# A change to a kernel

A Trainium2 kernel in raw Bass for eight cores. Each change is traced through the code before it is run; then its result is given, and at the end why.

## The inputs

From the reference program:

~~~python
D_MODEL = 1024
BATCH = 8
SEQ = 2048
DEPTH = 1
DEC_BATCH = 128
DEC_SEQ = 4
PAST_LEN = 16384
PAGE_SIZE = 128
D_MIX = D_MODEL
D_POOL = D_MIX // 2
D_CONV = D_MIX - D_POOL
POOL_WINDOWS = (2, 4, 8, 16)
N_POOL_GROUPS = len(POOL_WINDOWS)
POOL_GC = D_POOL // N_POOL_GROUPS
POOL_BUF = max(POOL_WINDOWS) - 1
N_CONV_HEADS = 8
CONV_HEAD_DIM = D_CONV // N_CONV_HEADS
CONV_W = 3
D_FF = 2816
D_IN_PROJ = D_POOL + 3 * D_CONV
RMS_EPS = 1e-6
kernel_name = 'hybrid_pool_shortconv_convffn_step'
def setup_inputs(seed: int = 0) -> dict:
    key = jax.random.key(seed)
    ks = jax.random.split(key, 24)
    f32 = jnp.float32
    nrm = lambda k, s, sc: jax.random.normal(k, s, f32) * sc
    return {
        'x_prompt': nrm(ks[0], (BATCH, SEQ, D_MODEL), 1.0),
        'x_sample': nrm(ks[1], (DEC_BATCH, DEC_SEQ, D_MODEL), 1.0),
        'state_pool': nrm(ks[2], (DEPTH, DEC_BATCH, POOL_BUF, D_POOL), 1.0),
        'state_conv': nrm(ks[3], (DEPTH, DEC_BATCH, CONV_W - 1, D_CONV), 1.0),
        'state_ffn': nrm(ks[4], (DEPTH, DEC_BATCH, CONV_W - 1, 2 * D_FF), 1.0),
        'c_prompt': nrm(ks[5], (BATCH, D_MODEL), 1.0),
        'c_sample': nrm(ks[6], (DEC_BATCH, D_MODEL), 1.0),
        'w_ada': nrm(ks[7], (DEPTH, D_MODEL, 6 * D_MODEL), 0.02),
        'b_ada': nrm(ks[8], (DEPTH, 6 * D_MODEL), 0.02),
        'g_pre_mix': 1.0 + nrm(ks[9], (DEPTH, D_MODEL), 0.05),
        'g_post_mix': 1.0 + nrm(ks[10], (DEPTH, D_MODEL), 0.05),
        'g_pre_ffn': 1.0 + nrm(ks[11], (DEPTH, D_MODEL), 0.05),
        'g_post_ffn': 1.0 + nrm(ks[12], (DEPTH, D_MODEL), 0.05),
        'w_in': nrm(ks[13], (DEPTH, D_MODEL, D_IN_PROJ), D_MODEL ** -0.5),
        'pool_w': nrm(ks[14], (DEPTH, N_POOL_GROUPS, POOL_GC, POOL_GC), POOL_GC ** -0.5),
        'pool_scale': 1.0 + nrm(ks[15], (DEPTH, D_POOL), 0.1),
        'conv_w': nrm(ks[16], (DEPTH, CONV_W, D_CONV), CONV_W ** -0.5),
        'w_out': nrm(ks[17], (DEPTH, D_MIX, D_MODEL), D_MIX ** -0.5),
        'ffn_w_up': nrm(ks[18], (DEPTH, D_MODEL, 2 * D_FF), D_MODEL ** -0.5),
        'ffn_conv_w': nrm(ks[19], (DEPTH, CONV_W, 2 * D_FF), CONV_W ** -0.5),
        'ffn_w_down': nrm(ks[20], (DEPTH, D_FF, D_MODEL), D_FF ** -0.5),
    }
~~~

## The kernel

This version passes the check below. Parts that the changes do not touch are left out, as marked.

~~~python
import numpy as np
from contextlib import ExitStack
import concourse.bass as bass
import concourse.mybir as mybir
from concourse.bass_utils import run_bass_kernel_spmd
F32 = mybir.dt.float32
BF16 = mybir.dt.bfloat16
AF = mybir.ActivationFunctionType
ALU = mybir.AluOpType
NCORES = 8
D = 1024
KC = 8
T = 2048
NS = 16
DS = 4
TS = NS * DS
# ... lines 17 to 21 left out
WIN = (2, 4, 8, 16)
PB = 15
NV = 196
V_GPRE = 0
V_GFFN = 8
V_BADA = 16
V_PSC = 48
# ... lines 29 to 34 left out
class Region:
# ... lines 36 to 40 left out
    def alias(self, olds):
        for o in olds:
            if o.w is not None:
                self.r.append(o.w)
            self.r.extend(o.r)
# ... lines 46 to 50 left out
class Op:
    __slots__ = ("eng", "fn", "deps", "order", "sig", "need", "dma", "sem", "n", "idx", "cost", "nbytes", "start", "fin")
# ... lines 53 to 59 left out
        self.eng = eng
# ... lines 61 to 67 left out
    def activation(self, out=None, in_=None, func=None, bias=None, scale=None, accum_out=None):
        self.us += 0.2 + 0.0008 * _free(in_) + (0.2 if accum_out is not None else 0.0) + (0.1 if scale is not None else 0.0)
# ... lines 70 to 79 left out
    def tensor_scalar(self, out, a, s1, s2, op0, op1=None):
        self._vec(out, 0.17, 0.0006)
# ... lines 82 to 93 left out
class Sched:
# ... lines 95 to 102 left out
        o.eng = eng
# ... lines 104 to 136 left out
    def op(self, eng, fn, reads=(), writes=(), deps=()):
        return self._mk(eng, fn, reads, writes, deps)
    def dma(self, eng, fn, sem, n, reads=(), writes=(), deps=()):
# ... lines 140 to 221 left out
    def emit(self, eng, e):
        waited = {}
        for o in self.ops[eng]:
# ... lines 225 to 229 left out
            for s, v in need.items():
                if waited.get(s, 0) < v:
# ... lines 232 to 247 left out
def mm_group(out_ap, lhs_list, rhs_list):
    def fn(e):
        n = len(lhs_list)
        inst = None
        for i in range(n):
            inst = e.matmul(out_ap, lhs_list[i], rhs_list[i], start=(i == 0), stop=(i == n - 1))
        return inst
    return fn
def mm_part(out_ap, lhs_list, rhs_list, first, last):
    def fn(e):
        n = len(lhs_list)
        inst = None
        for i in range(n):
            inst = e.matmul(out_ap, lhs_list[i], rhs_list[i], start=(first and i == 0), stop=(last and i == n - 1))
        return inst
    return fn
def tr_group(outs, ins, ident):
    def fn(e):
        inst = None
        for o, i in zip(outs, ins):
            inst = e.transpose(o, i, ident)
        return inst
    return fn
def build_program():
# ... lines 272 to 286 left out
    pw_d = din("pool_w", [128, 512])
# ... lines 288 to 300 left out
    arena = es.enter_context(nc.sbuf_tensor("arena", [128, ARENA_BYTES // 2], BF16))
    cur = [0]
    place = {}
    def alloc(shape, dtype):
        esz = 4 if dtype == F32 else 2
        n = 1
        for s in shape[1:]:
            n *= s
        off = cur[0]
        cur[0] += (n * esz + 31) // 32 * 32
        assert cur[0] <= ARENA_BYTES, ("SBUF arena overflow", cur[0])
        ap = arena[:, off // 2: off // 2 + n * esz // 2]
        if dtype == F32:
            ap = ap.bitcast(F32)
        if len(shape) == 3:
            ap = ap.rearrange("p (a b) -> p a b", b=shape[2])
        elif len(shape) == 4:
            ap = ap.rearrange("p (a b c) -> p a b c", b=shape[2], c=shape[3])
        if shape[0] < 128:
            ap = ap[0:shape[0]]
        place[id(ap)] = (off, off + n * esz)
        return ap
    def overlap(lo, hi, olds):
        return [r for ap, regs in olds if place[id(ap)][0] < hi and lo < place[id(ap)][1] for r in regs]
    VECS = alloc([128, NV], F32)
    VD = alloc([128, 16], F32)
    CTS = alloc([128, KC, 18], F32)
    SC = alloc([128, KC, 18], BF16)
    G18 = alloc([18, D], F32)
    G1T = alloc([128, KC, 17], F32)
    S1T = alloc([128, KC, 17], F32)
# ... lines 332 to 335 left out
    INVC = alloc([128, 4, 16], F32)
# ... lines 337 to 352 left out
    h2a_off = cur[0]
    H2A = alloc([128, KC, 1024], BF16)
    end = cur[0]
    cur[0] = h2a_off
    ROWB1 = alloc([128, D], F32)
    ROWG1 = alloc([128, D], F32)
    assert cur[0] <= end
    cur[0] = end
    win_off = cur[0]
    WINP = alloc([128, KC, 512], BF16)
# ... lines 363 to 369 stand in the diff
    TT_ = [alloc([128, VW], F32) for _ in range(2)]
    SBW = NS * (PB + DS)
    TP = [alloc([128, SBW], F32) for _ in range(2)]
    QB = [alloc([128, 514], F32) for _ in range(4)]
    XC = alloc([128, 512], F32)
    ACC = alloc([128, 512], F32)
    VS = alloc([128, 4, NS, PB + DS], F32)
    QS = alloc([128, 4, NS, 2 + DS], F32)
    XCS = alloc([128, TS], F32)
    ACCS = alloc([128, TS], F32)
    XN1 = [alloc([128, D], BF16) for _ in range(4)]
    x_end = max(cur[0], x_off + 4 * 4096 + NPAIR * 2 * (1024 + TS))
# ... lines 382 to 386 left out
    PADA = [alloc([128, KC, 256], BF16) for _ in range(8)]
    assert cur[0] <= y_end
    cur[0] = y_end
    BYS = alloc([128, KC, TS], BF16)
    GT1P = alloc([128, D], F32)
    GT1S = alloc([128, D], F32)
    XN2 = [alloc([128, D], BF16) for _ in range(4)]
    p1_end = cur[0]
    XNS = QB[0].bitcast(BF16)[:, 0:D]
    G2COLS = 1024 + TS
# ... lines 397 to 401 left out
    TSB = [alloc([128, 4, TS], F32) for _ in range(2)]
# ... lines 403 to 421 left out
    PS = es.enter_context(nc.psum_tensor("ps", [128, 8, 512], F32))
    def psb(b):
        return PS[:, b, :].bitcast(BF16)
# ... lines 425 to 427 left out
    K = Sched()
    R = Region
    r_ps = [R("ps%d" % i) for i in range(8)]
# ... lines 431 to 436 left out
    r_tmp = R("tmp")
    r_vecs, r_vd, r_sc, r_idb, r_invc, r_eps = [R(n) for n in
                                                             ("vecs", "vd", "sc", "idb", "invc", "eps")]
    r_g1, r_s1, r_g2, r_s2 = R("g1"), R("s1"), R("g2"), R("s2")
    r_gt1, r_gt = R("gt1"), R("gt")
# ... lines 442 to 450 left out
    def release_xt(i):
        assert i not in xt_free
        xt_free.append(i)
# ... lines 454 to 477 left out
    def dma1(eng, out_ap, in_ap, reads=(), writes=(), sem=None, deps=()):
        return K.dma(eng, lambda e: [e.dma_start(out=out_ap, in_=in_ap)], sem if sem is not None else next_misc(), 1,
                     reads=reads, writes=writes, deps=deps)
    def flat(ap):
        return ap.rearrange("p k n -> p (k n)")
    def ring_load(src):
        i = ring_i[0] % RING_N
        ring_i[0] += 1
        dma1("pool", flat(RING[i]), src, writes=[r_ring[i]], sem=s_ring[i])
        return i
    def tile_rows(t):
        return (t * 128, 128) if t < 16 else (T, TS)
    ST_SS1, ST_RS1, ST_SSM, ST_RSM, ST_SS2, ST_RS2, ST_SSF, ST_RSF = range(8)
    r_stat = [[R("stat%d_%d" % (k, t)) for t in range(17)] for k in range(8)]
    def rms_act(src_ap, rows, k_ss, k_rs, t, src_regs, junk, r_junk):
        K.op("act", lambda e: e.activation(out=junk, in_=src_ap, func=AF.Square, accum_out=STAT[0:rows, k_ss, t:t + 1]),
             reads=src_regs, writes=[r_stat[k_ss][t], r_junk])
        K.op("act", lambda e: e.activation(out=STAT[0:rows, k_rs, t:t + 1], in_=STAT[0:rows, k_ss, t:t + 1],
                                           func=AF.Sqrt, bias=EPSB[0:rows, :], scale=1.0 / D),
# ... lines 497 to 500 left out
    def load_x(t, src_d, reads=(), deps=(), eng="sp"):
        r0, rows = tile_rows(t)
        xi = next_xt()
        dma1(eng, XT[xi][0:rows, :], src_d[r0:r0 + rows, :], reads=reads, writes=[r_xt[xi]], sem=s_xt[xi] if eng == "sp" else None, deps=deps)
        return xi
    dma1("sp", CTS, cT_d.rearrange("(kc p) s -> p kc s", p=128), writes=[r_sc])
    dma1("sp", IDF, ident_d, writes=[r_tmp])
    dma1("sp", VECS, vecs_d, writes=[r_vecs])
    r_poolw = R("poolw")
    r_win = [R("win%d" % i) for i in range(5)]
    r_wout = [R("wout%d" % i) for i in range(2)]
    r_xn1 = [R("xn1_%d" % i) for i in range(4)]
    r_xn2 = [R("xn2_%d" % i) for i in range(4)]
    r_xns = R("xns")
    xload = {}
    def h_load(t, eng="sp"):
        xload[t] = load_x(t, x_d, eng=eng)
    def h_buf(t):
        return (XN2[0], r_xn2[0]) if t == 16 else (XN1[t % 4], r_xn1[t % 4])
    def h_act(t):
        r0, rows = tile_rows(t)
        xi = xload[t]
        xn, r_xn = h_buf(t)
        rms_act(XT[xi][0:rows, :], rows, ST_SS1, ST_RS1, t, [r_xt[xi]], xn[0:rows, :], r_xn)
    def h_dve(t):
        r0, rows = tile_rows(t)
        xi = xload.pop(t)
        xn, r_xn = h_buf(t)
        rms_recip(rows, ST_RS1, t)
        K.op("dve", lambda e: e.tensor_scalar(xn[0:rows, :], XT[xi][0:rows, :], STAT[0:rows, ST_RS1, t:t + 1], None, ALU.mult),
             reads=[r_xt[xi], r_stat[ST_RS1][t]], writes=[r_xn])
        release_xt(xi)
    for t in range(4):
        h_load(t)
    ada = {}
    r_pada = [R("pada%d" % i) for i in range(8)]
    def ada_src(vec, p):
        k = vec * 4 + p
        if vec < 2:
            return wada1_d[k * 128:(k + 1) * 128, :]
        return wada2_d[(k - 8) * 256:(k - 7) * 256, :].rearrange("(a q) n -> q a n", q=128)
    def ada_load(vec, p, deps=()):
        i = ada_i[0] % 2
# ... lines 544 to 560 stand in the diff
        for g, w in enumerate(WIN):
            for t in range(w - 1):
                inst = e.memset(INVC[:, g, t:t + 1], 1.0 / (t + 1))
            inst = e.memset(INVC[:, g, w - 1:16], 1.0 / w)
        return inst
    K.op("dve", _invc, writes=[r_invc])
    K.op("act", lambda e: e.activation(out=SC, in_=CTS, func=AF.Silu), reads=[r_sc], writes=[r_sc])
    K.op("dve", lambda e: e.tensor_copy(IDB, IDF), reads=[r_tmp], writes=[r_idb])
    def _vd(e):
        e.tensor_scalar(VD[:, 0:8], VECS[:, V_BADA + 8:V_BADA + 16], 1.0, None, ALU.add)
# ... lines 571 to 582 stand in the diff
    r_tp = [R("tp%d" % i) for i in range(2)]
    r_xc, r_acc, r_xcs, r_accs = R("xc"), R("acc"), R("xcs"), R("accs")
    r_vs = [R("vs%d" % i) for i in range(4)]
    r_qs = [R("qs%d" % i) for i in range(4)]
    r_rows1, r_rows2 = R("rows1"), R("rows2")
    r_hb = [[R("hb%d_%d" % (i, k)) for k in range(4)] for i in range(2)]
    r_hs = R("hs")
    r_by = [[R("by%d_%d" % (c, k)) for k in range(KC)] for c in range(4)]
    r_bys = [R("bys%d" % k) for k in range(KC)]
    def _z(e):
        inst = None
        for g in range(4):
            inst = e.memset(VB[g][:, 0:16], 0.0)
        for j in range(4):
            inst = e.memset(QB[j][:, 0:2], 0.0)
        for i in range(2):
            inst = e.memset(TP[i], 0.0)
        return inst
    K.op("pool", _z, writes=r_vb + r_qb + r_tp)
# ... lines 602 to 617 stand in the diff
        outs, ins = [], []
        for kk in range(2):
            for tt in range(4):
                outs.append(psb(bank)[:, kk * 512 + tt * 128:kk * 512 + (tt + 1) * 128])
                ins.append(xns[tt][:, (2 * gi + kk) * 128:(2 * gi + kk + 1) * 128])
        K.op("pe", tr_group(outs, ins, IDB), reads=r_xns_ + [r_idb], writes=[r_ps[bank]])
    def h_ev(gi, bank, eng, GT, ST, r_mod, dst, c0, r_dst):
        def f(e):
            inst = None
            for kk in range(2):
                kc = 2 * gi + kk
                o_, i_ = dst[:, kc, c0:c0 + 512], psb(bank)[:, kk * 512:(kk + 1) * 512]
                if eng == "act":
                    inst = e.activation(out=o_, in_=i_, func=AF.Identity, bias=ST[:, kc, 0:1], scale=GT[:, kc, 0:1])
                else:
                    inst = e.tensor_scalar(o_, i_, GT[:, kc, 0:1], ST[:, kc, 0:1], ALU.mult, ALU.add)
            return inst
        K.op(eng, f, reads=[r_ps[bank]] + r_mod, writes=[r_dst])
    def samp_tr_ev(bank, xn, r_xn, GT, ST, r_mod, dst, c0, r_dst):
        K.op("pe", tr_group([psb(bank)[:, kc * 128:kc * 128 + TS] for kc in range(KC)],
                            [xn[0:TS, kc * 128:(kc + 1) * 128] for kc in range(KC)], IDB[0:TS, 0:TS]),
             reads=[r_xn, r_idb], writes=[r_ps[bank]])
        src = psb(bank).rearrange("p (k n) -> p k n", k=KC)[:, :, 0:TS].rearrange("p k (s r) -> p k s r", r=DS)
        o_ = dst[:, :, c0:c0 + TS].rearrange("p k (s r) -> p k s r", r=DS)
        chain(K, "dve", [lambda e: e.tensor_tensor(o_, src, GT[:, :, 1:17].unsqueeze(3).to_broadcast([128, KC, NS, DS]), ALU.mult),
                         lambda e: e.tensor_tensor(o_, o_, ST[:, :, 1:17].unsqueeze(3).to_broadcast([128, KC, NS, DS]), ALU.add)],
              [r_ps[bank]] + r_mod, [r_dst])
    def h_T(c, gi, bank, eng):
        h_tr(gi, bank, XN1, r_xn1)
        h_ev(gi, bank, eng, G1T, S1T, [r_g1, r_s1], HB[c % 2], 0, r_hb[c % 2][gi])
    def ada_piece(vec, p, bank, dst, r_dst, bcol, gcol):
        wt, r_wt = ada.pop((vec, p))
        def f(e):
            inst = None
            for q in range(2):
                for kc in range(KC):
                    inst = e.matmul(PS[:, bank, q * 18:(q + 1) * 18], wt[:, kc, q * 128:(q + 1) * 128], SC[:, kc, :],
                                    start=(kc == 0), stop=(kc == KC - 1))
            return inst
        op = K.op("pe", f, reads=[r_wt, r_sc], writes=[r_ps[bank]])
        src = PS[:, bank, 0:36].rearrange("p (q s) -> p q s", q=2)[:, :, 0:17]
        d = dst[:, 2 * p:2 * p + 2, :]
        b = (VD if gcol is not None else VECS)[:, bcol + 2 * p:bcol + 2 * p + 2].unsqueeze(2).to_broadcast([128, 2, 17])
        fns = [lambda e: e.tensor_tensor(d, src, b, ALU.add)]
        if gcol is not None:
            g_ = VECS[:, gcol + 2 * p:gcol + 2 * p + 2].unsqueeze(2).to_broadcast([128, 2, 17])
            fns.append(lambda e: e.tensor_tensor(d, d, g_, ALU.mult))
        chain(K, "dve", fns, [r_ps[bank], r_vd, r_vecs], [r_dst])
        return op
    def gate_piece(vec, p, bank, rowb, rowg, r_rows, dstP, dstS, r_dst):
        wt, r_wt = ada.pop((vec, p))
        sl = slice(p * 256, (p + 1) * 256)
        K.op("pe", mm_group(PS[0:18, bank, 0:256], [SC[:, kc, :] for kc in range(KC)], [wt[:, kc, :] for kc in range(KC)]),
             reads=[r_wt, r_sc], writes=[r_ps[bank]])
        chain(K, "dve", [lambda e: e.tensor_tensor(G18[:, sl], PS[0:18, bank, 0:256], rowb[0:18, sl], ALU.add),
                         lambda e: e.tensor_tensor(G18[:, sl], G18[:, sl], rowg[0:18, sl], ALU.mult)],
              [r_ps[bank], r_rows], [r_g18])
        if p == 3:
            scr = dout("scr%d" % vec, [18, D])
            r_scr = R("scr%d" % vec)
            out_ops.append(dma1("sp", scr, G18, reads=[r_g18], writes=[r_scr]))
# ... lines 679 to 696 stand in the diff
    def mm_seq(jobs):
        def f(e):
            inst = None
            for (o_, l_, r_, st, sp_) in jobs:
# ... lines 701 to 708 stand in the diff
                 writes=[r_wout[hb]])
# ... lines 710 to 733 stand in the diff
        for lev in range(g + 1, 0, -1):
            sh = 1 << (lev - 1)
            bounds.append((sh, max(cur_lo, sh)))
            cur_lo = max(cur_lo - sh, 0)
        bounds.reverse()
        srcb, rsrc = V, rV
        for n_, (sh, lo_) in enumerate(bounds):
            dstb, rdst = TT_[n_ % 2], r_tt[n_ % 2]
            K.op("dve", lambda e, dstb=dstb, srcb=srcb, lo_=lo_, sh=sh: e.tensor_tensor(
                dstb[:, lo_:528], srcb[:, lo_:528], srcb[:, lo_ - sh:528 - sh], ALU.add), reads=[rsrc], writes=[rdst])
            srcb, rsrc = dstb, rdst
        Sw, rSw = srcb, rsrc
        Dt, rD = BY[c % 3][:, g, :], r_by[c][g]
        fns = [lambda e: e.scalar_tensor_tensor(Dt, Sw[:, 16:528], 1.0 / w, V[:, 16:528], ALU.mult, ALU.subtract)]
        if c == 0:
# ... lines 749 to 757 stand in the diff
            vf = VS[:, g, :, :].rearrange("p s r -> p (s r)")
            ps3 = PS[:, sbank, 0:TS]
            K.op("act", lambda e: e.activation(out=v3[:, :, PB:PB + DS], in_=ps3.rearrange("p (s r) -> p s r", r=DS),
                                               func=AF.Copy), reads=[r_ps[sbank]], writes=[r_vs[g]])
            srcb, rsrc = vf, r_vs[g]
            for n_ in range(g + 1):
                sh = 1 << n_
                lo_ = sh
                dstb, rdst = TP[n_ % 2], r_tp[n_ % 2]
                K.op("dve", lambda e, dstb=dstb, srcb=srcb, lo_=lo_, sh=sh: e.tensor_tensor(
                    dstb[:, lo_:SBW], srcb[:, lo_:SBW], srcb[:, lo_ - sh:SBW - sh], ALU.add), reads=[rsrc], writes=[rdst])
                srcb, rsrc = dstb, rdst
            s3 = srcb.rearrange("p (s r) -> p s r", r=PB + DS)
# ... lines 771 to 777 stand in the diff
        for hb in range(2):
            op = K.op("pe", mm_group(PS[:, b + hb, :], [POOLW[:, g, :]], [WOUT[:, g, hb * 512:(hb + 1) * 512]]),
                      reads=[r_poolw, r_wout[0]], writes=[r_ps[b + hb]])
        K.op("act", lambda e: e.activation(out=WOUT[:, g, :], in_=PS[:, b:b + 2, :].rearrange("p a n -> p (a n)"), func=AF.Copy),
             reads=[r_ps[b], r_ps[b + 1]], writes=[r_wfold[g]])
    def V_item(c, j, samp):
        bx, bc, bb = 2, 3, 4
        sbank = misc_bank() if samp else None
        for n_, bk in enumerate((bx, bc, bb)):
            K.op("pe", mm_seq(proj(c, bk, WINJ[j], 128 * n_, sbank, 64 * n_)),
                 reads=[r_win[1 + j]] + r_hb[c % 2] + ([r_hs] if samp else []),
                 writes=[r_ps[bk]] + ([r_ps[sbank]] if samp else []))
        w0 = VECS[:, V_CW + 0 * 4 + j:V_CW + 0 * 4 + j + 1]
        w1 = VECS[:, V_CW + 1 * 4 + j:V_CW + 1 * 4 + j + 1]
        w2 = VECS[:, V_CW + 2 * 4 + j:V_CW + 2 * 4 + j + 1]
        Q, rQ = QB[j], r_qb[j]
        K.op("act", lambda e: e.activation(out=XC, in_=PS[:, bx, :], func=AF.Copy), reads=[r_ps[bx]], writes=[r_xc])
        K.op("dve", lambda e: e.tensor_tensor(Q[:, 2:514], PS[:, bc, :], XC, ALU.mult), reads=[r_ps[bc], r_xc], writes=[rQ])
        K.op("act", lambda e: e.activation(out=ACC, in_=Q[:, 2:514], func=AF.Copy, scale=w2), reads=[rQ, r_vecs], writes=[r_acc])
        K.op("dve", lambda e: e.scalar_tensor_tensor(ACC, Q[:, 1:513], w1, ACC, ALU.mult, ALU.add), reads=[rQ, r_vecs], writes=[r_acc])
        K.op("dve", lambda e: e.scalar_tensor_tensor(ACC, Q[:, 0:512], w0, ACC, ALU.mult, ALU.add), reads=[rQ, r_vecs], writes=[r_acc])
        K.op("dve", lambda e: e.tensor_tensor(BY[c % 3][:, 4 + j, :], ACC, PS[:, bb, :], ALU.mult),
             reads=[r_acc, r_ps[bb]], writes=[r_by[c][4 + j]])
        if c < 3:
            K.op("act", lambda e: e.activation(out=Q[:, 0:2], in_=Q[:, 512:514], func=AF.Copy), reads=[], writes=[rQ])
        else:
            K.op("pool", lambda e: e.tensor_copy(NPC[:, j, PB:PB + 2], Q[:, 512:514]), reads=[rQ], writes=[r_npc[4 + j]])
        if samp:
            sb = PS[:, sbank, 0:3 * TS]
            q3 = QS[:, j, :, :]
            a3 = ACCS.rearrange("p (s r) -> p s r", r=DS)
            K.op("act", lambda e: e.activation(out=XCS, in_=sb[:, 0:TS], func=AF.Copy), reads=[r_ps[sbank]], writes=[r_xcs])
            K.op("dve", lambda e: e.tensor_tensor(q3[:, :, 2:6], sb[:, TS:2 * TS].rearrange("p (s r) -> p s r", r=DS),
                                                  XCS.rearrange("p (s r) -> p s r", r=DS), ALU.mult),
                 reads=[r_ps[sbank], r_xcs], writes=[r_qs[j]])
            K.op("act", lambda e: e.activation(out=a3, in_=q3[:, :, 2:2 + DS], func=AF.Copy, scale=w2),
                 reads=[r_qs[j], r_vecs], writes=[r_accs])
            chain(K, "dve", [
                lambda e: e.scalar_tensor_tensor(a3, q3[:, :, 1:1 + DS], w1, a3, ALU.mult, ALU.add),
                lambda e: e.scalar_tensor_tensor(a3, q3[:, :, 0:DS], w0, a3, ALU.mult, ALU.add)], [r_qs[j], r_vecs], [r_accs])
            K.op("dve", lambda e: e.tensor_tensor(BYS[:, 4 + j, :], ACCS, sb[:, 2 * TS:3 * TS], ALU.mult),
                 reads=[r_accs, r_ps[sbank]], writes=[r_bys[4 + j]])
# ... lines 820 to 823 left out
    def post_b1(t, b, xi, k_ss, k_rs, GTt, r_gtt, final):
        r0, rows = tile_rows(t)
        psv = PS[0:rows, b:b + 2, :].rearrange("p a n -> p (a n)")
        rms_act(psv, rows, k_ss, k_rs, t, [r_ps[b], r_ps[b + 1]], TMP[0:rows, :], r_tmp)
        rms_recip(rows, k_rs, t)
        K.op("dve", lambda e: e.scalar_tensor_tensor(TMP[0:rows, :], psv, STAT[0:rows, k_rs, t:t + 1], GTt[0:rows, :],
                                                     ALU.mult, ALU.mult),
             reads=[r_ps[b], r_ps[b + 1], r_stat[k_rs][t], r_gtt], writes=[r_tmp])
        K.op("dve",
             lambda e: e.tensor_tensor(XT[xi][0:rows, :], TMP[0:rows, :], XT[xi][0:rows, :], ALU.add),
             reads=[r_tmp], writes=[r_xt[xi]])
        return dma1("sp", y_d[r0:r0 + rows, :], XT[xi][0:rows, :], reads=[r_xt[xi]], writes=[r_yd[t]], sem=s_o_xt[xi])
    def O_mm(t, b):
        r0, rows = tile_rows(t)
        if t == 16:
            lhs = [BYS[:, kc, :] for kc in range(KC)]
            rr = r_bys
        else:
            lhs = [BY[(t // 4) % 3][:, kc, (t % 4) * 128:(t % 4 + 1) * 128] for kc in range(KC)]
            rr = r_by[t // 4]
        for hb in range(2):
            K.op("pe", mm_group(PS[0:rows, b + hb, :], lhs, [WOUT[:, kc, hb * 512:(hb + 1) * 512] for kc in range(KC)]),
                 reads=rr + r_wfold + [r_wout[1]], writes=[r_ps[b + hb]])
        GTt = GT1S if t == 16 else GT1P
        post_b1(t, b, oload[t], ST_SSM, ST_RSM, GTt, r_gt1, False)
    def b2_buf(t):
        return (XNS, r_xns) if t == 16 else (XN2[t % 4], r_xn2[t % 4])
# ... lines 851 to 855 left out
    def b2_dve(t):
        r0, rows = tile_rows(t)
        xi = oload.pop(t)
        xn, r_xn = b2_buf(t)
        rms_recip(rows, ST_RS2, t)
        K.op("dve", lambda e: e.tensor_scalar(xn[0:rows, :], XT[xi][0:rows, :], STAT[0:rows, ST_RS2, t:t + 1], None, ALU.mult),
             reads=[r_xt[xi], r_stat[ST_RS2][t]], writes=[r_xn])
        release_xt(xi)
    r_h2 = [[R("h2_%d_%d" % (c, k)) for k in range(4)] for c in range(4)]
    r_h2s = R("h2s")
    def h2_T(c, gi, bank, eng):
# ... lines 867 to 873 stand in the diff
            h2_T(c, gi, misc_bank(), "act" if gi < 3 else "dve")
    def o_tile(t, b):
        O_load(t)
        O_mm(t, b)
    def b2(t):
        b2_act(t)
        b2_dve(t)
# ... lines 881 to 932 stand in the diff
                    ada_piece(4, k, misc_bank(), G2T, r_g2, 8, V_GFFN)
                else:
                    ada_piece(3, k - 4, misc_bank(), S2T, r_s2, V_BADA + 16, None)
                if k < 6:
                    ada_load(*((4, k + 2) if k < 2 else (3, k - 2)))
        if n == 8:
            for t in (14, 15):
                h_load(t)
    p1x = ([(HB[i], r_hb[i]) for i in range(2)] + [(HS, [r_hs]), (POOLW, [r_poolw])] +
           [(ap, [rr]) for aps, rs in ((VB, r_vb), (TT_, r_tt), (TP, r_tp), (QB, r_qb), (XN1, r_xn1)) for ap, rr in zip(aps, rs)] +
           [(XC, [r_xc]), (ACC, [r_acc]), (XCS, [r_xcs]), (ACCS, [r_accs]), (VS, r_vs), (QS, r_qs)])
    for rr in [r for c in (2, 3) for r in r_h2[c]] + [r_h2s, r_gt]:
        rr.alias(r_win)
    r_xns.alias(r_qb[0:1] + r_qb[1:2])
    gate2 = [lambda p=p: gate_piece(5, p, 6 + p % 2, ROWB2, ROWG2, r_rows2, GTP, GTS, r_gt) for p in range(4)]
    ffn_wi = {}
    def ffn_load(gi, i):
        if i < NPAIR and (gi, i) not in ffn_wi:
            ffn_wi[(gi, i)] = ring_load(wup_d[i * 128:(i + 1) * 128, :])
    def state_out():
        out_ops.append(dma1("sp", nps_d, VS.rearrange("p a b c -> p (a b c)"), reads=r_vs, deps=[last_p]))
        out_ops.append(dma1("sp", ncs_d, QS.rearrange("p a b c -> p (a b c)"), reads=r_qs, deps=[last_p]))
        out_ops.append(dma1("sp", npc_d, flat(NPC), reads=r_npc))
# ... lines 956 to 962 left out
    p1x.append((QB[0], [r_xns]))
    for ap, rr in zip(TB2, r_t2):
        rr.alias(overlap(place[id(ap)][0], place[id(ap)][1], p1x))
    def g_alias(i):
# ... lines 967 to 970 left out
        r_g[i].alias(regs)
        r_gs[i // 2].alias(regs)
    for rr in r_usb + r_tsb:
        rr.alias(r_win)
# ... lines 975 to 980 left out
    p1y = ([(WOUT, r_wout + r_wfold), (BY[0], r_by[0] + r_by[3]), (BY[1], r_by[1]), (BYS, r_bys), (GT1P, [r_gt1]), (GT1S, [r_gt1])] +
           [(ap, [rr]) for ap, rr in zip(XN2, r_xn2)])
    def load_wdn(q):
        lo = place[id(WDN)][0] + q * 4 * D
        r_wdn[q].alias(overlap(lo, lo + 4 * D, p1y))
        dma1("pool", flat(WDN[:, 2 * q:2 * q + 2, :]), wdn_d[:, 2 * q * D:(2 * q + 2) * D], writes=[r_wdn[q]])
    def fw_of(kk, c):
        return VECS[:, V_FW + kk * NCH + c:V_FW + kk * NCH + c + 1]
    def corr_compute():
        w0 = VECS[:, V_FW:V_FW + NCH]
        w1 = VECS[:, V_FW + NCH:V_FW + 2 * NCH]
        tmp = TSB[0].rearrange("p c n -> p (c n)")[:, 0:NCH]
        h0, h1 = HALO[:, :, 0], HALO[:, :, 1]
        K.op("pool", lambda e: e.tensor_tensor(CORR[:, :, 1], h1, w0, ALU.mult), reads=r_halo + [r_vecs], writes=[r_corr])
        K.op("pool", lambda e: e.tensor_tensor(CORR[:, :, 0], h0, w0, ALU.mult), reads=r_halo + [r_vecs], writes=[r_corr])
        K.op("pool", lambda e: e.tensor_tensor(tmp, h1, w1, ALU.mult), reads=r_halo + [r_vecs], writes=[r_tsb[0]])
# ... lines 997 to 1002 left out
    def ffn_group(gi, hook):
        samp = (gi == 1)
        Hx = H2B if samp else H2A
        h2r = [r for c in (2 * gi, 2 * gi + 1) for r in r_h2[c]] + ([r_h2s] if samp else [])
        fix = []
        def chunk(i, ab):
# ... lines 1009 to 1011 left out
            wi = ffn_wi[(gi, i)]
            b0 = next_pair()
            bs = 6 + pb % 2
            psv = PS[:, b0:b0 + 2, :].rearrange("p a n -> p (a n)")
            psx = PS[:, bs, q * TS:(q + 1) * TS]
            jobs = []
            for kc in range(KC):
                l_ = RING[wi][:, kc, ab * 128:(ab + 1) * 128]
                st, sp_ = kc == 0, kc == KC - 1
                if samp:
                    jobs.append((psx, l_, Hx[:, kc, 1024:1024 + TS], st, sp_))
                jobs.append((PS[:, b0, :], l_, Hx[:, kc, 0:512], st, sp_))
                jobs.append((PS[:, b0 + 1, :], l_, Hx[:, kc, 512:1024], st, sp_))
            rp = [r_ps[b0], r_ps[b0 + 1]]
            K.op("pe", mm_seq(jobs), reads=[r_ring[wi]] + h2r, writes=rp + ([r_ps[bs]] if samp else []))
            ti = ab * NT2 + i % NT2
            tv, rT = TB2[ti], r_t2[ti]
            if samp:
# ... lines 1030 to 1032 left out
            def f_t0(e):
                e.activation(out=hdst, in_=psv[:, 1022:1024], func=AF.Copy)
                return e.activation(out=tv, in_=psv, func=AF.Copy, scale=fw_of(2, c))
# ... lines 1036 to 1298 left out
    return tuple(np.ascontiguousarray(a.astype(np.float32)) for a in (y_p, y_s, npp, ncp, nfp, nps, ncs, nfs))
~~~

## The check

Each version is built for the chip and then run in the instruction-level simulator with its race detector on. The run must end, and the outputs must be finite and agree with the reference within bounds. A version can fail by a data race, a semaphore race, a deadlock, NaN or inf, wrong values, a read of memory that it has not written, or a refusal by the build. The simulator fills memory that was never written with NaN and refuses most reads of bytes that still belong to an earlier tile.

## Change 1, to the kernel above

~~~diff
--- before.py
+++ after.py
@@ -363,7 +363,7 @@
     WINJ = [alloc([128, KC, 384], BF16) for _ in range(4)]
     x_off = cur[0]
     HB = [alloc([128, KC, 512], BF16) for _ in range(2)]
-    HS = alloc([128, KC, TS], BF16)
+    HS = alloc([128, KC, TS + 16], BF16)
     POOLW = alloc([128, 4, 128], BF16)
     VW = 528
     VB = [alloc([128, VW], F32) for _ in range(4)]
@@ -544,17 +544,19 @@
         ada_i[0] += 1
         dma1("pool", RING[i].rearrange("p (a k) n -> p a (k n)", k=4), ada_src(vec, p), writes=[r_ring[i]], sem=s_ring[i], deps=deps)
         ada[(vec, p)] = (RING[i], r_ring[i])
-    for v, vec in enumerate((1, 0)):
+    for p in range(4):
+        ada[(1, p)] = (PADA[4 + p], r_pada[4 + p])
+        ada[(0, p)] = (PADA[p], r_pada[p])
+    def pada_load(vec):
         for p in range(4):
-            dma1("pool", flat(PADA[v * 4 + p]), ada_src(vec, p), writes=[r_pada[v * 4 + p]])
-            ada[(vec, p)] = (PADA[v * 4 + p], r_pada[v * 4 + p])
+            ap, rr = ada[(vec, p)]
+            dma1("pool", flat(ap), ada_src(vec, p), writes=[rr])
+    pada_load(1)
     dma1("pool", flat(WINP), winp_d, writes=[r_win[0]])
     PWF = TMP[:, 128:128 + 512]
     r_pwf = R("pwf")
-    dma1("pool", PWF, pw_d, writes=[r_pwf])
     def winj_load(j):
         dma1("pool", flat(WINJ[j]), winj_d[j * 128:(j + 1) * 128, :], writes=[r_win[1 + j]])
-    winj_load(0)
     K.op("dve", lambda e: e.memset(EPSB, EPS), writes=[r_eps])
     def _invc(e):
         inst = None
@@ -571,12 +573,6 @@
         return e.tensor_scalar(VD[:, 8:16], VECS[:, V_BADA + 24:V_BADA + 32], 1.0, None, ALU.add)
     K.op("dve", _vd, reads=[r_vecs], writes=[r_vd])
     r_g18 = R("g18")
-    def _pw(e):
-        inst = None
-        for g in range(4):
-            inst = e.tensor_scalar(POOLW[:, g, :], PWF[:, g * 128:(g + 1) * 128], VECS[:, V_PSC + g:V_PSC + g + 1], None, ALU.mult)
-        return inst
-    K.op("dve", _pw, reads=[r_pwf, r_tmp, r_vecs], writes=[r_poolw])
     r_vb = [R("vb%d" % i) for i in range(4)]
     r_qb = [R("qb%d" % i) for i in range(4)]
     r_tt = [R("tt%d" % i) for i in range(2)]
@@ -602,16 +598,13 @@
     for t in range(4):
         h_act(t)
         h_dve(t)
-    h_load(16)
-    h_act(16)
-    h_dve(16)
-    winj_load(1)
-    h_load(4, "pool")
-    h_load(5, "pool")
-    winj_load(2)
-    h_load(6, "pool")
-    h_load(7, "pool")
-    winj_load(3)
+    for t in range(4, 8):
+        h_load(t, "pool")
+    pada_load(0)
+    winj_load(0)
+    dma1("pool", PWF, pw_d, writes=[r_pwf])
+    for j in range(1, 4):
+        winj_load(j)
     dma1("pool", VS.rearrange("p a b c -> p (a b c)"), stp_d, writes=r_vs)
     dma1("pool", QS.rearrange("p a b c -> p (a b c)"), stc_d, writes=r_qs)
     def h_tr(gi, bank, xns, r_xns_):
@@ -679,18 +672,20 @@
             K.dma("sp", lambda e: [e.dma_start(out=dstP, in_=scr[0:1, :].to_broadcast([128, D]))] +
                   [e.dma_start(out=dstS[r:TS:DS, :], in_=scr[1:1 + NS, :]) for r in range(DS)], next_misc(), 1 + DS,
                   reads=[r_scr], writes=[r_dst])
-    start_banks = [6, 7, 0, 1]
-    for gi in range(4):
-        h_tr(gi, start_banks[gi], XN1, r_xn1)
-    for p in range(4):
-        ada_piece(1, p, 4 + p % 2, G1T, r_g1, 0, V_GPRE)
-    for p in range(4):
-        ada_piece(0, p, 4 + p % 2, S1T, r_s1, V_BADA, None)
-    for gi in range(4):
-        h_ev(gi, start_banks[gi], ("act", "dve")[gi % 2], G1T, S1T, [r_g1, r_s1], HB[0], 0, r_hb[0][gi])
-    samp_tr_ev(2, XN2[0], r_xn2[0], G1T, S1T, [r_g1, r_s1], HS, 0, r_hs)
+    def h_ev0(gi, bank, eng, dst, r_dst):
+        def f(e):
+            inst = None
+            for kk in range(2):
+                kc = 2 * gi + kk
+                o_, i_ = dst[:, kc, 0:512], psb(bank)[:, kk * 512:(kk + 1) * 512]
+                if eng == "act":
+                    inst = e.activation(out=o_, in_=i_, func=AF.Copy, scale=G1T[:, kc, 0:1])
+                else:
+                    inst = e.tensor_scalar(o_, i_, G1T[:, kc, 0:1], None, ALU.mult)
+            return inst
+        K.op(eng, f, reads=[r_ps[bank], r_g1], writes=[r_dst])
     misc_b = [0]
-    misc_set = [[6, 7, 1]]
+    misc_set = [[6, 7, 0, 1]]
     def misc_bank():
         misc_b[0] += 1
         return misc_set[0][misc_b[0] % len(misc_set[0])]
@@ -701,8 +696,6 @@
                 inst = e.matmul(o_, l_, r_, start=st, stop=sp_)
             return inst
         return f
-    for rr in r_wout + [r for c in range(2) for r in r_by[c]]:
-        rr.alias(r_pada)
     def wout_load():
         for hb in range(2):
             dma1("pool", WOUT[:, 4 * hb:4 * hb + 4, :], wout_d[4 * hb * 128:(4 * hb + 4) * 128, :].rearrange("(k q) n -> q k n", q=128),
@@ -710,24 +703,34 @@
         K.dma("pool", lambda e: [e.dma_start(out=ROWB1[0:18, :], in_=rows_d[0:1, :].to_broadcast([18, D])),
                                  e.dma_start(out=ROWG1[0:18, :], in_=rows_d[1:2, :].to_broadcast([18, D]))], next_misc(), 2,
               writes=[r_rows1])
-    def proj(c, bank, wt, col0, sbank, scol):
+    def proj(c, bank, wt, col0, sbank, scol, ns=TS):
         jobs = []
         for kc in range(KC):
             w = wt[:, kc, col0:col0 + 128]
             jobs.append((PS[:, bank, :], w, HB[c % 2][:, kc, :], kc == 0, kc == KC - 1))
             if sbank is not None:
-                jobs.append((PS[:, sbank, scol:scol + TS], w, HS[:, kc, :], kc == 0, kc == KC - 1))
+                jobs.append((PS[:, sbank, scol:scol + ns], w, HS[:, kc, 0:ns], kc == 0, kc == KC - 1))
         return jobs
     p_n = [0]
     def P_item(c, g, samp):
+        op, sbank = P_mm(c, g, samp)
+        P_win(c, g, samp, sbank)
+        return op
+    def P_mm(c, g, samp):
         w = WIN[g]
         p_n[0] += 1
-        BP = 0 if p_n[0] <= 6 and p_n[0] % 2 == 0 else 5
+        BP = 2 if p_n[0] <= 8 and p_n[0] % 2 == 0 else 5
         sbank = misc_bank() if samp else None
-        op = K.op("pe", mm_seq(proj(c, BP, WINP, g * 128, sbank, 0)), reads=[r_win[0]] + r_hb[c % 2] + ([r_hs] if samp else []),
+        op = K.op("pe", mm_seq(proj(c, BP, WINP, g * 128, sbank, 0, TS + 16)), reads=[r_win[0]] + r_hb[c % 2] + ([r_hs] if samp else []),
                   writes=[r_ps[BP]] + ([r_ps[sbank]] if samp else []))
         V, rV = VB[g], r_vb[g]
+        if samp:
+            K.op("act", lambda e: e.activation(out=V[:, 0:16], in_=PS[:, sbank, TS:TS + 16], func=AF.Copy), reads=[r_ps[sbank]], writes=[rV])
         K.op("act", lambda e: e.activation(out=V[:, 16:528], in_=PS[:, BP, :], func=AF.Copy), reads=[r_ps[BP]], writes=[rV])
+        return op, sbank
+    def P_win(c, g, samp, sbank):
+        w = WIN[g]
+        V, rV = VB[g], r_vb[g]
         bounds = []
         cur_lo = 16
         scur = 0
@@ -749,9 +752,9 @@
             fns.append(lambda e: e.tensor_tensor(Sw[:, 16:32], Sw[:, 16:32], INVC[:, g, :], ALU.mult))
             fns.append(lambda e: e.tensor_tensor(Dt[:, 0:16], Sw[:, 16:32], V[:, 16:32], ALU.subtract))
         chain(K, "dve", fns, [rSw, rV, r_invc], [rD, rSw])
-        if c < 3:
+        if c in (0, 2):
             K.op("act", lambda e: e.activation(out=V[:, 1:16], in_=V[:, 513:528], func=AF.Copy), reads=[], writes=[rV])
-        else:
+        elif c == 3:
             K.op("pool", lambda e: e.tensor_copy(NPC[:, g, 0:PB], V[:, 513:528]), reads=[rV], writes=[r_npc[g]])
         if samp:
             v3 = VS[:, g, :, :]
@@ -771,7 +774,6 @@
             K.op("dve", lambda e: e.scalar_tensor_tensor(BYS[:, g, :].rearrange("p (s r) -> p s r", r=DS), s3[:, :, PB:PB + DS],
                                                          1.0 / w, v3[:, :, PB:PB + DS], ALU.mult, ALU.subtract),
                  reads=[rsrc, r_vs[g]], writes=[r_bys[g]])
-        return op
     r_wfold = [R("wfold%d" % g) for g in range(4)]
     def wfold(g):
         b = 0 if g % 2 == 0 else 6
@@ -867,7 +869,6 @@
         h_tr(gi, bank, XN2, r_xn2)
         dst, c0 = (H2A if c < 2 else H2B), (c % 2) * 512
         h_ev(gi, bank, eng, G2T, S2T, [r_g2, r_s2], dst, c0, r_h2[c][gi])
-    gate1 = [lambda p=p: gate_piece(2, p, p % 2, ROWB1, ROWG1, r_rows1, GT1P, GT1S, r_gt1) for p in range(4)]
     H2Areg = [r_h2[c][k] for c in range(2) for k in range(4)]
     def h2_all(c):
         for gi in range(4):
@@ -881,52 +882,96 @@
     later = {}
     def at(n, f):
         later.setdefault(n, []).append(f)
+    raw_banks = [6, 7, 0, 1]
+    for gi in range(4):
+        h_tr(gi, raw_banks[gi], XN1, r_xn1)
+    for p in range(4):
+        ada_piece(1, p, 4 + p % 2, G1T, r_g1, 0, V_GPRE)
+    for gi in range(4):
+        h_ev0(gi, raw_banks[gi], ("act", "dve")[gi % 2], HB[0], r_hb[0][gi])
+    for g in range(4):
+        P_mm(0, g, False)
+    for t in range(4, 8):
+        h_act(t)
+        h_dve(t)
+    for gi in range(4):
+        h_tr(gi, 3 + gi % 2, XN1, r_xn1)
+        h_ev0(gi, 3 + gi % 2, "act", HB[1], r_hb[1][gi])
+    h_load(16)
+    h_act(16)
+    h_dve(16)
+    for p in range(4):
+        ada_piece(0, p, 3 + p % 2, S1T, r_s1, V_BADA, None)
+    for g in range(4):
+        P_win(0, g, False, None)
+        P_mm(1, g, False)
+    for gi in range(4):
+        h_ev(gi, raw_banks[gi], ("act", "dve")[gi % 2], G1T, S1T, [r_g1, r_s1], HB[0], 0, r_hb[0][gi])
+    for gi in range(4):
+        h_T(1, gi, misc_bank(), ("act", "dve")[gi % 2])
+    samp_tr_ev(misc_bank(), XN2[0], r_xn2[0], G1T, S1T, [r_g1, r_s1], HS, 0, r_hs)
+    K.op("act", lambda e: e.activation(out=HS[:, :, TS:TS + 16], in_=HB[1][:, :, 496:512], func=AF.Copy), reads=r_hb[1], writes=[r_hs])
+    def _pw(e):
+        inst = None
+        for g in range(4):
+            inst = e.tensor_scalar(POOLW[:, g, :], PWF[:, g * 128:(g + 1) * 128], VECS[:, V_PSC + g:V_PSC + g + 1], None, ALU.mult)
+        return inst
+    K.op("dve", _pw, reads=[r_pwf, r_tmp, r_vecs], writes=[r_poolw])
+    for t in range(8, 12):
+        h_load(t, "pool")
+    for rr in r_wout:
+        rr.alias(r_pada[0:4])
+    for rr in [r for c in range(2) for r in r_by[c]]:
+        rr.alias(r_pada[4:8])
+    wout_load()
+    for p in range(2):
+        ada_load(2, p)
+    for k, (c, j) in enumerate(((0, 0), (1, 0), (0, 1), (1, 1), (0, 2), (0, 3), (1, 2), (1, 3))):
+        if k == 6:
+            for gi in range(4):
+                h_T(2, gi, misc_bank(), "act" if gi < 3 else "dve")
+        V_item(c, j, c == 1)
+        if k < 4:
+            P_win(1, k, False, None)
+        if k in (2, 3):
+            for t in (8, 9) if k == 2 else (10, 11):
+                h_act(t)
+                h_dve(t)
+    for p in range(4):
+        gate_piece(2, p, misc_bank(), ROWB1, ROWG1, r_rows1, GT1P, GT1S, r_gt1)
+        if p < 2:
+            ada_load(2, p + 2)
+        else:
+            ada_load(4, p - 2)
+        if p == 1:
+            for t in (12, 13):
+                h_load(t, "pool")
+    for g in range(4):
+        wfold(g)
+    misc_set[0] = [6, 7]
     LAG = 8
-    for n in range(16):
+    for n in range(8, 16):
         c, s = n // 4, n % 4
-        samp = (c == 1)
-        if n == 6:
-            misc_set[0] = [6, 7]
-        if 0 <= n - LAG:
-            o_tile(n - LAG, 0)
+        samp = (c == 2)
+        o_tile(n - LAG, 0)
         if n == LAG + 5:
             for rr in H2Areg:
                 rr.alias([r_rows1])
             h2_all(0)
         if 0 <= n - LAG - 1:
             b2(n - LAG - 1)
-        if c < 3:
-            for t in ({1: [0, 1], 2: [2, 3]} if c == 0 else {0: [0, 1], 1: [2, 3]}).get(s, []):
-                t = 4 * (c + 1) + t
+        if n in (8, 9):
+            for t in ((12, 13) if n == 8 else (14, 15)):
                 h_act(t)
                 h_dve(t)
-        if n == 2:
-            for t in range(8, 12):
-                h_load(t, "pool")
-            wout_load()
-            for p in range(2):
-                ada_load(2, p)
-        if n == 6:
-            for t in (12, 13):
-                h_load(t, "pool")
-        if c < 3 and s == (3 if c == 0 else 2):
+        if n == 10:
             for gi in range(4):
-                h_T(c + 1, gi, misc_bank(), "act" if gi < 3 else "dve")
+                h_T(3, gi, misc_bank(), "act" if gi < 3 else "dve")
         if n == 12:
             for rr in r_by[3]:
                 rr.alias(r_by[0])
         last_p = P_item(c, s, samp)
-        V_item(c, s, samp)
-        if n == 7:
-            for g in range(4):
-                wfold(g)
-        if n in (6, 7):
-            for p in (2 * (n - 6), 2 * (n - 6) + 1):
-                gate1[p]()
-                if p < 2:
-                    ada_load(2, p + 2)
-                else:
-                    ada_load(4, p - 2)
+        V_item(c, s, False)
         if 9 <= n < 13:
             for k in (2 * (n - 9), 2 * (n - 9) + 1):
                 if k < 4:
~~~

### Trace

Step 1. The hunks, in diff order.
- `HS` becomes `[128, KC, TS + 16]`.
- `ada[(1, p)]` moves to `PADA[4 + p]` and `ada[(0, p)]` to `PADA[p]`. Their loads split into `pada_load(1)` and `pada_load(0)`; the `PWF` and `winj_load` DMAs move later.
- `_pw` moves later.
- Tile 16 loads after tiles 4 to 7.
- `h_ev0` is new: scale by `G1T`, no shift. `misc_set` becomes `[6, 7, 0, 1]`, and the alias of `r_wout`/`r_by` moves.
- `proj` gains `ns`. `P_item` splits into `P_mm` and `P_win`, with alternate bank 2. The pooling halo copies of `V` run only for c 0 and 2.
- `gate1` goes.
- A prologue handles chunks 0 and 1; the loop runs n = 8..15, with sample pooling at c == 2.

Step 2. Space for `HS`. It grows from 1024 to 1280 bytes. The x region now sums as 16384 (`HB`) + 1280 + 1024 (`POOLW`) + 8448 (`VB`) + 4224 (`TT_`) + 2432 (`TP`) + 8320 (`QB`) + 4096 (`XC`, `ACC`) + 4864 (`VS`) + 1536 (`QS`) + 512 + 8192 (`XN1`) = 61312. With `NPAIR` = 2816/128 = 22, the other arm of `x_end = max(...)` is 16384 + 44 * 1088 = 64256. The maximum is still that arm, so nothing after `x_end` moves. Later aliases use `place`, and `p1x` holds `(HS, [r_hs])`.

Step 3. Does pooling without the shift give the right value? `h_ev0` leaves xn*G in `HB`, so `V` lacks a constant WINP·S. The output is window mean minus `V`, and a constant cancels there. The first positions of chunk 0 divide by t+1 through `INVC`, with zero history from `_z`; the sum of t+1 terms times 1/(t+1) cancels the constant as well. Chunk 1 takes the unshifted halo `V[:, 1:16]` from `V[:, 513:528]`, since c = 0 is in `(0, 2)`. Both sides are unshifted, so this is consistent.

Step 4. Chunk 2 is shifted; what is its halo? `HS[:, :, TS:TS + 16]` receives `HB[1][:, :, 496:512]`. That copy follows `h_T(1, ...)` and lists `reads=r_hb[1]`, so it sees the shifted values. `proj` with ns = 80 puts those positions in `PS[:, sbank, 64:80]`, and the act copy puts them in `V[:, 0:16]`. A copied halo would place position 497 at `V[:, 1]`; here column 1 is position 497 too. For w = 16 the furthest index read is 1. Chunk 1 makes no copy, chunk 2 copies for chunk 3, and chunk 3 writes `NPC` from shifted `V`. The values hold.

Step 5. Is `V` overwritten early? Per g the order is `P_mm(0,g)`, `P_win(0,g)` with its halo copy, `P_mm(1,g)`, then `P_win(1,k)` for k < 4, then `P_mm(2,g)` at n = 8+g. `rV` is listed at each write and read.

Step 6. Are the PSUM transposes of chunk 0 kept until the second evacuation? They sit in banks 6, 7, 0, 1. Up to the final `h_ev`, `ada_piece(1)` uses 4 and 5, `P_mm` uses 5 and 2 for `p_n` 1 to 8, and the chunk 1 transposes and `ada_piece(0)` use 3 and 4. No `misc_bank()` call comes before that `h_ev`. From `p_n` = 9 the bank is always 5, while `V_item` holds 2, 3, 4, `o_tile` 0 and 1, and misc 6 and 7. Each user names `r_ps`. Bank 6, gi = 0 is read by act both times and bank 7 by dve both times.

Step 7. Is the input of the second transpose of chunk 1 intact? `XN1` holds tiles 4..7 from `h_act`/`h_dve`; the next writer is `h_act(8)` at k == 2, after `h_T(1, ...)`, with `r_xn1` listed. Chunk 0 never needs a second transpose. `HB[0]` becomes chunk 2 at k == 6, and the last chunk 0 item is k == 5, (0, 3). Every (0, j) precedes (1, j), so the `QB[j]` halo order holds. `h_ev` writes `r_hb[0]`, so it follows the `P_mm(0)` reads.

Step 8. Suspicion: `P_win(0, g)` writes `BY[0][:, g, :]` before `r_by` gets `rr.alias(r_pada[4:8])`. Bytes first: eight `PADA` take 32768; `WOUT` takes 16384 and each `BY` 8192. With `WOUT` first, `PADA[4:8]` lies under `BY[0]` and `BY[1]`, as the split aliases assume; the lines placing them are left out. `PADA[4 + p]` holds vec 1, read on PE by `ada_piece(1, p)`. That piece's DVE chain reads `r_ps[bank]`, so DVE itself waits for each of the four PE reads. `h_ev0` needs `r_g1` after the last of them, `P_mm(0)` needs `r_hb[0]`, `V` needs that matmul, and `P_win` needs `V`. The write is thus ordered after the reads and their loads even without the alias.

Step 9. The other half, `PADA[0:4]`, is read by `ada_piece(0)`. `wout_load()` runs after `rr.alias(r_pada[0:4])`, which by then includes those reads. `BY[1]` and the V half of `BY[0]` are first written after the second alias. That closes both.

Step 10. Moved `PWF`. It sits in `TMP[:, 128:640]`. Between its DMA and `_pw`, do any printed lines write `TMP`? `h_act` uses `xn` as junk, and `post_b1` comes at n = 8, writing `r_tmp`, which `_pw` reads. `wfold` waits on `r_poolw`. Clean.

Step 11. Slots and rings. Tiles 4..7 load after 0..3 are released, 16 after 4..7, 8..11 after 16, and 12, 13 after 8..11 (k = 2, 3). Tiles 14, 15 load at the end of n = 8 and are consumed at n = 9. At most four are out before `o_tile` starts, and each stage depends only on earlier ones, so no cycle shows. `ada_load` alternates two ring slots: (2,0), (2,1), then one reload after each `gate_piece`.

Step 12. Samples. `HS[0:64]` is written by `samp_tr_ev` and the tail by act, both under `r_hs`, before `V_item(1, 0)`. The pool part runs at n = 8..11, using `VS` and `BYS`; `last_p` is still (3, 3). `P_mm` returns `op, sbank`, `P_item` receives them and passes `sbank` to `P_win`, so no name is missing. `h_ev0` uses Copy with a per-partition scale, a form `V_item` also uses, and `tensor_scalar` from PSUM into bf16 SBUF, which the Trainium skill allows for VectorE reads.

Step 13. Misc DMA semaphores are drawn in a new order. `next_misc` and the scheduler's handling of reuse are left out, so nothing is settled there. The Trainium skill warns that two DMAs in flight on one semaphore can satisfy a wait early; no printed line shows that here.

Step 14. Weighing. No printed line yields a fault. The riskiest new access is `P_win(0, g)` writing `BY[0]` over `PADA[4:6]` ahead of its alias. It is closed by the `[r_ps[bank], r_vd, r_vecs]` reads of the `ada_piece` chain on the same DVE. What remains unseen is the `WOUT`/`BY` placement and misc semaphore reuse. The forecast is a pass, with a race as the leading alternative.

Verdict before the run: it passes the check (chance of passing: 82 in 100).

### Result

The version passed the check.

## Why change 1 passed

A near version failed with a data race:

~~~text
RaceCondition: Single-core race (core 0)
READ(arena) without proper synchronization with prior op WRITE(arena) that updates misc28 to 16, but this READ only waited on misc28 >= 0. The prior op is SDMA packets on SWDGE queue 0 (qPoolDynamic) engines 0,1,2,3,4,5,6,7,8,9,10,11,12,13,14,15 (#24 on engine 0).
Prior Instruction I-7094 :  PL DMACopy out=[dt.bfloat16@arena_set+80224:[[105984, 128], [1024, 4], [1, 1024]]] in=[dt.float32@w_out_set:[[1024, 128], [131072, 4], [1, 1024]]] queue=qPoolDynamic mode=Copy oob_is_err=True cce_op=AluOpType.bypass single_packet=False ant_dge_precooked=False  update:S[misc28]+=16
[cut]
~~~

From that version to this one:

~~~diff
--- before.py
+++ after.py
@@ -697,8 +697,4 @@
             return inst
         return f
-    for rr in r_wout:
-        rr.alias(r_pada[0:4])
-    for rr in [r for c in range(2) for r in r_by[c]]:
-        rr.alias(r_pada[4:8])
     def wout_load():
         for hb in range(2):
@@ -924,4 +920,8 @@
     for t in range(8, 12):
         h_load(t, "pool")
+    for rr in r_wout:
+        rr.alias(r_pada[0:4])
+    for rr in [r for c in range(2) for r in r_by[c]]:
+        rr.alias(r_pada[4:8])
     wout_load()
     for p in range(2):
~~~

The fragile place is the reuse of the `PADA` bytes by `WOUT`. `Region.alias` copies `o.w` and `o.r` as they stand when it is called: `self.r.append(o.w)`, `self.r.extend(o.r)`. A reader recorded later is never added.

In the kernel before the change the alias stood after both `ada_piece` loops, so it held their PE reads. The change moves those loops into the prologue. The near version left the alias just after `mm_seq`, ahead of them. It therefore copied only the `pada_load` writes, and the `w_out` DMA had nothing to make it wait for the matmuls of `ada_piece(0, ...)`.

The message fits. I-7094 copies `w_out_set` into the arena on qPoolDynamic, and a READ of the arena waited only for misc28 >= 0. The reader is cut from the message; it is likely a `PADA[0:4]` matmul.

Here `rr.alias(r_pada[0:4])` comes after the `ada_piece(0, ...)` loop and immediately before `wout_load()`, so the DMA inherits those PE reads. The rule comes from the code of `alias`; the message shows the cost of breaking it. `P_win(0, g)` writes `BY[0]` before its alias, but waits through `r_g1`, `h_ev0`, `P_mm` and `V` on every `ada_piece(1, ...)` read.

On a chip. No chip run of this version is shown, and a pass in the simulator leaves that open.

The trace in hindsight. The forecast was right. Step 9 decided it: the alias "by then includes those reads". That is exactly what the near version lacked. Step 8 correctly closed the early `BY[0]` write by the dependency chain.

Step 14 is false in "`P_win(0, g)` writing `BY[0]` over `PADA[4:6]`": with g from 0 to 3 it writes 4 * 512 * 2 = 4096 bytes, which is `PADA[4]` alone under the assumed layout. It also ranked that write as riskiest, while the near run broke at `WOUT`.

The byte sums of step 2 recount correctly. Steps 8 and 9 assumed the unprinted order of `WOUT` and `BY`, and step 13 left `next_misc` open. The pass settles both doubts for this simulated run only.

To carry over. When readers of a buffer move later in a builder whose alias call snapshots dependencies, check that the alias still comes after the last reader is recorded and before the new owner's first write, or that another dependency chain orders that write.
